# FFN stage: vector-engine clearing of the hidden pad columns and the accounting of the down-product read-out semaphore

A Trainium2 kernel in raw Bass, reviewed for correctness before it was run.

## The reference

~~~python
import jax, jax.numpy as jnp
from jax import lax
import numpy as np
D_MODEL = 1024
BATCH = 1
SEQ = 1024
DEPTH = 1
CHUNK = 64
Q_BLOCK = 128
SGU_CHUNK = 128
HEAD_DIM = 64
D_ATTN = D_MODEL // 2
N_ATTN_HEADS = D_ATTN // HEAD_DIM
D_SGU = D_MODEL // 2
SGU_GROUP_DIM = 64
N_SGU_GROUPS = D_SGU // SGU_GROUP_DIM
D_MIX = D_ATTN + D_SGU
D_IN = 3 * D_ATTN + N_ATTN_HEADS + 2 * D_SGU
D_FF = -(-8 * D_MODEL // (3 * 256)) * 256
EPS = 1e-6
def rms_norm(x, g):
    xf = x.astype(jnp.float32)
    y = xf * lax.rsqrt(jnp.mean(xf * xf, axis=-1, keepdims=True) + EPS)
    return (y * g.astype(jnp.float32)).astype(x.dtype)
def layer_norm(x, g, b):
    xf = x.astype(jnp.float32)
    mu = jnp.mean(xf, axis=-1, keepdims=True)
    xc = xf - mu
    y = xc * lax.rsqrt(jnp.mean(xc * xc, axis=-1, keepdims=True) + EPS)
    return (y * g.astype(jnp.float32) + b.astype(jnp.float32)).astype(x.dtype)
def forgetting_attention(q, k, v, log_f):
    B, S, H, Dh = q.shape
    nb = S // Q_BLOCK
    c_bhs = jnp.cumsum(log_f, axis=1).transpose(0, 2, 1)
    q_blocks = q.reshape(B, nb, Q_BLOCK, H, Dh).transpose(1, 0, 2, 3, 4)
    cq_blocks = c_bhs.reshape(B, H, nb, Q_BLOCK).transpose(2, 0, 1, 3)
    starts = jnp.arange(nb, dtype=jnp.int32) * Q_BLOCK
    key_pos = jnp.arange(S, dtype=jnp.int32)
    scale = Dh ** -0.5
    def one_block(args):
        qb, cqb, start = args
        s = jnp.einsum('bqhd,bkhd->bhqk', qb, k).astype(jnp.float32) * scale
        s = s + cqb[..., :, None] - c_bhs[..., None, :]
        q_pos = start + jnp.arange(Q_BLOCK, dtype=jnp.int32)
        causal = key_pos[None, :] <= q_pos[:, None]
        s = jnp.where(causal, s, -jnp.inf)
        p = jax.nn.softmax(s, axis=-1).astype(v.dtype)
        return jnp.einsum('bhqk,bkhd->bqhd', p, v)
    out = lax.map(one_block, (q_blocks, cq_blocks, starts))
    return out.transpose(1, 0, 2, 3, 4).reshape(B, S, H * Dh)
def spatial_gating(z, ln_g, ln_b, w_s, b_s):
    B, S, _ = z.shape
    zu, zv = jnp.split(z, 2, axis=-1)
    zv = layer_norm(zv, ln_g, ln_b)
    nc = S // SGU_CHUNK
    zv = zv.reshape(B, nc, SGU_CHUNK, N_SGU_GROUPS, SGU_GROUP_DIM)
    pos = jnp.arange(SGU_CHUNK, dtype=jnp.int32) // CHUNK
    mask = (pos[None, :] <= pos[:, None]).astype(w_s.dtype)
    w = w_s * mask[None]
    mixed = jnp.einsum('gij,bcjgd->bcigd', w, zv) + b_s.T[None, None, :, :, None]
    return zu * mixed.reshape(B, S, D_SGU)
def first_inputs(seed: int = 0) -> dict:
    key = jax.random.key(seed)
    ks = jax.random.split(key, 14)
    f32 = jnp.float32
    nrm = lambda k, shape, s: jax.random.normal(k, shape, f32) * s
    head_bias = jnp.linspace(1.0, 5.0, N_ATTN_HEADS, dtype=f32)
    return {
        'x': jax.random.normal(ks[0], (BATCH, SEQ, D_MODEL), f32),
        'mix_norm_g': 1.0 + nrm(ks[1], (DEPTH, D_MODEL), 0.05),
        'w_in': nrm(ks[2], (DEPTH, D_MODEL, D_IN), D_MODEL ** -0.5),
        'b_f': head_bias[None, :] + nrm(ks[3], (DEPTH, N_ATTN_HEADS), 0.1),
        'sgu_ln_g': 1.0 + nrm(ks[4], (DEPTH, D_SGU), 0.05),
        'sgu_ln_b': nrm(ks[5], (DEPTH, D_SGU), 0.02),
        'w_s': nrm(ks[6], (DEPTH, N_SGU_GROUPS, SGU_CHUNK, SGU_CHUNK), 0.5 * SGU_CHUNK ** -0.5),
        'b_s': 1.0 + nrm(ks[7], (DEPTH, N_SGU_GROUPS, SGU_CHUNK), 0.1),
        'out_norm_g': 1.0 + nrm(ks[8], (DEPTH, D_MIX), 0.05),
        'w_out': nrm(ks[9], (DEPTH, D_MIX, D_MODEL), D_MIX ** -0.5),
        'ffn_norm_g': 1.0 + nrm(ks[10], (DEPTH, D_MODEL), 0.05),
        'w_gate_up': nrm(ks[11], (DEPTH, D_MODEL, 2 * D_FF), D_MODEL ** -0.5),
        'w_down': nrm(ks[12], (DEPTH, D_FF, D_MODEL), D_FF ** -0.5),
        'final_norm_g': 1.0 + nrm(ks[13], (D_MODEL,), 0.05),
    }
def first_block(x, mix_norm_g, w_in, b_f, sgu_ln_g, sgu_ln_b, w_s, b_s, out_norm_g, w_out,
              ffn_norm_g, w_gate_up, w_down, final_norm_g):
    B, S, _ = x.shape
    for l in range(DEPTH):
        xn = rms_norm(x, mix_norm_g[l])
        h = xn @ w_in[l]
        q, k, v, f_logit, z = jnp.split(
            h, [D_ATTN, 2 * D_ATTN, 3 * D_ATTN, 3 * D_ATTN + N_ATTN_HEADS], axis=-1)
        q = q.reshape(B, S, N_ATTN_HEADS, HEAD_DIM)
        k = k.reshape(B, S, N_ATTN_HEADS, HEAD_DIM)
        v = v.reshape(B, S, N_ATTN_HEADS, HEAD_DIM)
        log_f = jax.nn.log_sigmoid(f_logit.astype(jnp.float32) + b_f[l].astype(jnp.float32))
        attn = forgetting_attention(q, k, v, log_f)
        sgu = spatial_gating(jax.nn.gelu(z, approximate=False),
                             sgu_ln_g[l], sgu_ln_b[l], w_s[l], b_s[l])
        merged = jnp.concatenate(
            [rms_norm(attn, out_norm_g[l, :D_ATTN]), rms_norm(sgu, out_norm_g[l, D_ATTN:])], axis=-1)
        x = x + merged @ w_out[l]
        xn = rms_norm(x, ffn_norm_g[l])
        gate, up = jnp.split(xn @ w_gate_up[l], 2, axis=-1)
        x = x + (jax.nn.silu(gate) * up) @ w_down[l]
    return rms_norm(x, final_norm_g)
D_MIX_2 = D_MODEL
SC_WIDTH = D_MIX_2 // 4
SC_GROUPS = 4
SC_KERNEL = 3
GDN_WIDTH = D_MIX_2 // 2
GDN_HEADS = 4
GDN_HEAD_DIM = GDN_WIDTH // GDN_HEADS
GDN_CONV = 4
GDN_CHUNK = 64
SB_WIDTH = D_MIX_2 - SC_WIDTH - GDN_WIDTH
SB_HEADS = 4
SB_HEAD_DIM = SB_WIDTH // SB_HEADS
SB_BLOCK = 128
D_FF_2 = 256 * ((8 * D_MODEL // 3 + 255) // 256)
FFN_CONV = 3
NORM_EPS = 1e-6
SPLIT_SIZES = (SC_WIDTH, SC_WIDTH, SC_WIDTH,
               GDN_WIDTH, GDN_WIDTH, GDN_WIDTH, GDN_WIDTH, GDN_HEADS, GDN_HEADS,
               SB_WIDTH, SB_WIDTH, SB_WIDTH)
D_IN_PROJ = 3 * SC_WIDTH + 4 * GDN_WIDTH + 2 * GDN_HEADS + 3 * SB_WIDTH
def rmsnorm(x, w):
    xf = x.astype(jnp.float32)
    y = xf * lax.rsqrt(jnp.mean(xf * xf, axis=-1, keepdims=True) + NORM_EPS) * w.astype(jnp.float32)
    return y.astype(x.dtype)
def l2norm(x):
    xf = x.astype(jnp.float32)
    return xf * lax.rsqrt(jnp.sum(xf * xf, axis=-1, keepdims=True) + NORM_EPS)
def causal_dwconv(x, w):
    K, C = w.shape
    return lax.conv_general_dilated(
        x, w[:, None, :].astype(x.dtype), window_strides=(1,), padding=[(K - 1, 0)],
        dimension_numbers=('NWC', 'WIO', 'NWC'), feature_group_count=C)
def split_columns(proj):
    points = [int(p) for p in np.cumsum(np.array(SPLIT_SIZES))[:-1]]
    return jnp.split(proj, points, axis=-1)
def gated_delta_rule_chunked(q, k, v, g, beta):
    f32 = jnp.float32
    Bsz, L, H, Dk = q.shape
    Dv = v.shape[-1]
    N = L // GDN_CHUNK
    def to_chunks(t):
        t = t.reshape((Bsz, N, GDN_CHUNK, H) + t.shape[3:])
        return jnp.moveaxis(t, 3, 1)
    q = to_chunks(q.astype(f32)) * (Dk ** -0.5)
    k = to_chunks(k.astype(f32))
    v = to_chunks(v.astype(f32))
    beta = to_chunks(beta.astype(f32))
    g = jnp.cumsum(to_chunks(g.astype(f32)), axis=-1)
    idx = jnp.arange(GDN_CHUNK)
    causal = idx[:, None] >= idx[None, :]
    strict = idx[:, None] > idx[None, :]
    decay = jnp.exp(jnp.where(causal, g[..., :, None] - g[..., None, :], -jnp.inf))
    k_beta = k * beta[..., None]
    lower = jnp.where(strict, jnp.einsum('bhncd,bhnsd->bhncs', k_beta, k) * decay, 0.0)
    lhs = lower + jnp.eye(GDN_CHUNK, dtype=f32)
    rhs = jnp.concatenate([v * beta[..., None], k_beta * jnp.exp(g)[..., None]], axis=-1)
    sol = lax.linalg.triangular_solve(lhs, rhs, left_side=True, lower=True, unit_diagonal=True)
    u, w = sol[..., :Dv], sol[..., Dv:]
    attn_intra = jnp.where(causal, jnp.einsum('bhncd,bhnsd->bhncs', q, k) * decay, 0.0)
    def step(S, inp):
        q_i, k_i, u_i, w_i, g_i, a_i = inp
        v_new = u_i - jnp.einsum('bhcd,bhde->bhce', w_i, S)
        o = jnp.einsum('bhcd,bhde->bhce', q_i * jnp.exp(g_i)[..., None], S) + \
            jnp.einsum('bhcs,bhse->bhce', a_i, v_new)
        g_last = g_i[..., -1]
        S = S * jnp.exp(g_last)[..., None, None] + \
            jnp.einsum('bhcd,bhce->bhde', k_i * jnp.exp(g_last[..., None] - g_i)[..., None], v_new)
        return S, o
    xs = tuple(jnp.moveaxis(t, 2, 0) for t in (q, k, u, w, g, attn_intra))
    S0 = jnp.zeros((Bsz, H, Dk, Dv), f32)
    _, outs = lax.scan(step, S0, xs)
    return outs.transpose(1, 0, 3, 2, 4).reshape(Bsz, L, H, Dv)
def stick_breaking_attention(q, k, v):
    L, D = q.shape[1], q.shape[-1]
    scale = D ** -0.5
    q_off = jnp.arange(SB_BLOCK)
    outs = []
    for blk in range(L // SB_BLOCK):
        start, end = blk * SB_BLOCK, (blk + 1) * SB_BLOCK
        z = jnp.einsum('bqhd,bkhd->bhqk', q[:, start:end], k[:, :end]).astype(jnp.float32) * scale
        strict = jnp.arange(end)[None, :] < (start + q_off)[:, None]
        log_beta = jax.nn.log_sigmoid(z)
        log_one_minus = jnp.where(strict, jax.nn.log_sigmoid(-z), 0.0)
        tail = lax.cumsum(log_one_minus, axis=3, reverse=True) - log_one_minus
        A = jnp.where(strict, jnp.exp(log_beta + tail), 0.0)
        outs.append(jnp.einsum('bhqk,bkhd->bqhd', A.astype(v.dtype), v[:, :end]))
    return jnp.concatenate(outs, axis=1)
def second_inputs(seed: int = 0) -> dict:
    key = jax.random.key(seed)
    ks = jax.random.split(key, 16)
    f32 = jnp.float32
    nrm = lambda k, shape: jax.random.normal(k, shape, f32)
    dt = jnp.exp(jax.random.uniform(ks[6], (DEPTH, GDN_HEADS), f32, np.log(1e-3), np.log(1e-1)))
    return {
        'x': nrm(ks[0], (BATCH, SEQ, D_MODEL)),
        'w_norm_mix': 1.0 + 0.02 * nrm(ks[1], (DEPTH, D_MODEL)),
        'w_mix_in': nrm(ks[2], (DEPTH, D_MODEL, D_IN_PROJ)) * D_MODEL ** -0.5,
        'w_sconv': nrm(ks[3], (DEPTH, SC_KERNEL, SC_WIDTH)) * SC_KERNEL ** -0.5,
        'w_gdn_conv': nrm(ks[4], (DEPTH, GDN_CONV, 3 * GDN_WIDTH)) * GDN_CONV ** -0.5,
        'gdn_a_log': jnp.log(jax.random.uniform(ks[5], (DEPTH, GDN_HEADS), f32, 1.0, 16.0)),
        'gdn_dt_bias': dt + jnp.log(-jnp.expm1(-dt)),
        'w_gdn_norm': 1.0 + 0.02 * nrm(ks[7], (DEPTH, GDN_HEAD_DIM)),
        'w_mix_out': nrm(ks[8], (DEPTH, D_MIX_2, D_MODEL)) * D_MIX_2 ** -0.5,
        'w_norm_ffn': 1.0 + 0.02 * nrm(ks[9], (DEPTH, D_MODEL)),
        'w_ffn_up': nrm(ks[10], (DEPTH, D_MODEL, 2 * D_FF_2)) * D_MODEL ** -0.5,
        'w_ffn_conv': nrm(ks[11], (DEPTH, FFN_CONV, 2 * D_FF_2)) * FFN_CONV ** -0.5,
        'w_ffn_down': nrm(ks[12], (DEPTH, D_FF_2, D_MODEL)) * D_FF_2 ** -0.5,
        'w_norm_final': 1.0 + 0.02 * nrm(ks[13], (D_MODEL,)),
    }
def second_block(x, w_norm_mix, w_mix_in, w_sconv, w_gdn_conv, gdn_a_log, gdn_dt_bias, w_gdn_norm,
              w_mix_out, w_norm_ffn, w_ffn_up, w_ffn_conv, w_ffn_down, w_norm_final):
    Bsz, L, _ = x.shape
    f32 = jnp.float32
    for l in range(DEPTH):
        h = rmsnorm(x, w_norm_mix[l])
        proj = h @ w_mix_in[l]
        (sc_b, sc_c, sc_h, gq, gk, gv, gz, ga, gb, sq, sk, sv) = split_columns(proj)
        y_sc = sc_b * causal_dwconv(sc_c * sc_h, w_sconv[l])
        qkv = jax.nn.silu(causal_dwconv(jnp.concatenate([gq, gk, gv], axis=-1), w_gdn_conv[l]))
        gq, gk, gv = jnp.split(qkv, 3, axis=-1)
        heads = lambda t: t.reshape(Bsz, L, GDN_HEADS, GDN_HEAD_DIM)
        beta = jax.nn.sigmoid(gb.astype(f32))
        g = -jnp.exp(gdn_a_log[l].astype(f32)) * jax.nn.softplus(ga.astype(f32) + gdn_dt_bias[l].astype(f32))
        o = gated_delta_rule_chunked(l2norm(heads(gq)), l2norm(heads(gk)), heads(gv), g, beta)
        o = rmsnorm(o, w_gdn_norm[l]) * jax.nn.silu(heads(gz).astype(f32))
        y_gdn = o.reshape(Bsz, L, GDN_WIDTH).astype(x.dtype)
        sb_heads = lambda t: t.reshape(Bsz, L, SB_HEADS, SB_HEAD_DIM)
        y_sb = stick_breaking_attention(sb_heads(sq), sb_heads(sk), sb_heads(sv)).reshape(Bsz, L, SB_WIDTH)
        x = x + jnp.concatenate([y_sc, y_gdn, y_sb], axis=-1) @ w_mix_out[l]
        h = rmsnorm(x, w_norm_ffn[l])
        u = causal_dwconv(h @ w_ffn_up[l], w_ffn_conv[l])
        gate, val = jnp.split(u, 2, axis=-1)
        x = x + (jax.nn.silu(gate) * val) @ w_ffn_down[l]
    return rmsnorm(x, w_norm_final)
def setup_inputs(seed=0):
    out = dict(first_inputs(seed))
    for name, value in second_inputs(seed + 1).items():
        if name != "x":
            out[name + "_2"] = value
    return out
def reference(
    x, mix_norm_g, w_in, b_f, sgu_ln_g, sgu_ln_b, w_s, b_s, out_norm_g, w_out, ffn_norm_g,
    w_gate_up, w_down, final_norm_g, w_norm_mix_2, w_mix_in_2, w_sconv_2, w_gdn_conv_2,
    gdn_a_log_2, gdn_dt_bias_2, w_gdn_norm_2, w_mix_out_2, w_norm_ffn_2, w_ffn_up_2,
    w_ffn_conv_2, w_ffn_down_2, w_norm_final_2,
):
    x = first_block(
        x, mix_norm_g, w_in, b_f, sgu_ln_g, sgu_ln_b, w_s, b_s, out_norm_g, w_out, ffn_norm_g,
        w_gate_up, w_down, final_norm_g,
    )
    return second_block(
        x, w_norm_mix_2, w_mix_in_2, w_sconv_2, w_gdn_conv_2, gdn_a_log_2, gdn_dt_bias_2,
        w_gdn_norm_2, w_mix_out_2, w_norm_ffn_2, w_ffn_up_2, w_ffn_conv_2, w_ffn_down_2,
        w_norm_final_2,
    )
_drawn_inputs = setup_inputs
def setup_inputs(seed=0):
    import zlib
    import numpy as np
    out = dict(_drawn_inputs(seed))
    spreads = {}
    factors = {'sgu_ln_g': 3.972,
     'sgu_ln_b': 8.0,
     'w_gdn_norm_2': 8.0,
     'w_norm_ffn_2': 4.312,
     'w_norm_final_2': 2.784}
    for name, (base, spread) in spreads.items():
        noise = np.random.default_rng([zlib.crc32(name.encode()), seed]).standard_normal(out[name].shape)
        drawn = base * np.exp(spread * noise) if base else spread * noise
        out[name] = __import__('jax').numpy.asarray(drawn.astype(out[name].dtype))
    for name, factor in factors.items():
        out[name] = (out[name] * factor).astype(out[name].dtype)
    return out
~~~

## The kernel before

This version passed the check below.

Parts that the change does not touch are left out, as marked.

~~~python
from contextlib import ExitStack
import concourse.bass as bass
from concourse import mybir
ALU = mybir.AluOpType
ACT = mybir.ActivationFunctionType
AX = mybir.AxisListType.X
F32 = mybir.dt.float32
F32R = mybir.dt.float32r
P = 128
S = 1024
D = 1024
NT = S // P
KD = D // P
HALF = 512
NB = 8
EPS = 1e-6
NEG = -1e30
KB = 1024
BASE = 17 * KB
RING = 4
FF = 2816
FI = FF // 256
HA = 8
DH = 64
D_IN = 2568
class Machine:
    pass
def setup(nc, ctx, a):
# ... lines 29 to 31 left out
    m.psum = [ctx.enter_context(nc.psum_tensor(f"bank{b}", [P, HALF], F32)) for b in range(NB)]
# ... lines 33 to 43 left out
    m.loaded = [ctx.enter_context(nc.semaphore(f"slice_loaded{u}")) for u in range(RING)]
    m.hi_done = ctx.enter_context(nc.semaphore("slice_hi_done"))
    m.split = ctx.enter_context(nc.semaphore("slice_split"))
    m.used = ctx.enter_context(nc.semaphore("slice_used"))
    m.slices = 0
    m.norms = m.turns = 0
    m.sem = lambda name: ctx.enter_context(nc.semaphore(name))
# ... lines 51 to 57 left out
    m.norm_lo = m.sem("norm_lo")
    m.dve_step = m.sem("dve_step")
    m.act_step = m.sem("act_step")
    m.dve_steps = m.act_steps = 0
    return m
ROW = {"mix_norm_g": 0, "out_norm_g": 8, "ffn_norm_g": 16, "w_norm_mix_2": 24, "w_norm_ffn_2": 32,
       "b_s": 40, "w_sconv_2": 48, "w_gdn_conv_2": 54, "w_gdn_norm_2": 102}
ROWS1 = 103
COL_FFC = ROWS1
# ... lines 67 to 100 left out
def in_turn(m, eng, name):
    sem = m.dve_step if name == "dve" else m.act_step
    def step(ins):
        if name == "dve":
            m.dve_steps += 1
            n = m.dve_steps
        else:
            m.act_steps += 1
# ... lines 109 to 365 left out
def mix1_stage(m, attn, gated, zu, zv, v, q, k_, csum, w_sT):
# ... lines 367 to 373 left out
    NU = len(units)
# ... lines 375 to 380 left out
    with nc.Block() as block:
# ... lines 382 to 420 left out
                if i >= 4:
                    pe.wait_ge(ptd, bank1(u))
                if u:
                    pe.wait_ge(outd, u)
                for j in range(i + 1):
                    mm = pe.matmul(m.psum[6][:, 64 * (u % 2):64 * (u % 2) + 64], pt[:, u % 2, j, :],
                                   v[:, j, h * DH:(h + 1) * DH], start=j == 0, stop=j == i)
                mm.then_inc(pv, 1)
            scores(0)
            for u in range(NU):
                if u + 1 < NU:
                    scores(u + 1)
                turn(u)
                if u:
                    values(u - 1)
            values(NU - 1)
        @block.vector
        def _(dve):
            for g in range(8):
                dve.wait_ge(sgu, g + 1)
                dve.scalar_tensor_tensor(gated[:, :, g * 64:(g + 1) * 64],
                                         m.psum[g][:, :].rearrange("p (c d) -> p c d", c=NT),
                                         m.cols[:, ROW["b_s"] + g:ROW["b_s"] + g + 1],
                                         zu[:, :, g * 64:(g + 1) * 64], ALU.add, ALU.mult).then_inc(sgu_out, 1)
            def score(u):
                h, i = units[u]
                if i == 0:
                    for c in range(2):
                        dve.wait_ge(cbp, 2 * h + c + 1)
                        dve.tensor_copy(cb[:, c * HALF:(c + 1) * HALF], m.psum[7][:, :]).then_inc(cbs, 1)
                    dve.wait_ge(cbs, 2 * h + 2)
                    dve.tensor_tensor(cbd[:, :, :], cb[:, :].rearrange("p (t n) -> p t n", n=P),
                                      m.causal[:, :].unsqueeze(1).to_broadcast([P, NT, P]), ALU.add).then_inc(m.dve_step, 1)
                    m.dve_steps += 1
                    dve.wait_ge(m.dve_step, m.dve_steps)
                s = u % 2
                dve.wait_ge(qk, u + 1)
                if u >= 2:
                    dve.wait_ge(turned, u - 1)
                c0, d0 = i // 4, (i % 4) * P
                first = m0 if i else mx
                ins = dve.tensor_tensor_reduce(sc[:, s, i * P:(i + 1) * P], m.psum[2 * s + c0][:, d0:d0 + P],
                                               cbd[:, i, :], 1.0, NEG * 10, ALU.add, ALU.max, first[:, u:u + 1])
                ins.then_inc(mxs, 1)
                nmx[0] += 1
                dve.wait_ge(mxs, nmx[0])
                parts = [(c, min(i * P, c + HALF)) for c in range(0, i * P, HALF)]
                for n, (c, e) in enumerate(parts):
                    src = m0 if n == 0 else mx2
                    dst = mx if n == len(parts) - 1 else mx2
                    ins = dve.tensor_tensor_reduce(sc[:, s, c:e], m.psum[2 * s + c // HALF][:, 0:e - c],
                                                   cb[:, c:e], 1.0, src[:, u:u + 1], ALU.add, ALU.max, dst[:, u:u + 1])
                    ins.then_inc(mxs, 1)
                    nmx[0] += 1
                    dve.wait_ge(mxs, nmx[0])
                dve.tensor_scalar(nm[:, u:u + 1], mx[:, u:u + 1], -1.0, None, ALU.mult).then_inc(scored, 1)
            def second_bank(u):
                h, i = units[u]
                if i >= 4:
                    dve.wait_ge(turned, u + 1)
                    if u >= 2:
                        dve.wait_ge(pv, u - 1)
                    dve.tensor_copy(pt[:, u % 2, 4:i + 1, :],
                                    m.psum[5][:, 0:(i - 3) * P].rearrange("p (j n) -> p j n", n=P)).then_inc(ptd, 1)
            def out(u):
                h, i = units[u]
                dve.wait_ge(expd, u + 1)
                step(dve.reciprocal(rl[:, u:u + 1], ls[:, u:u + 1]))
                dve.wait_ge(pv, u + 1)
                dve.tensor_scalar(attn[:, i, h * DH:(h + 1) * DH], m.psum[6][:, 64 * (u % 2):64 * (u % 2) + 64],
                                  rl[:, u:u + 1], None, ALU.mult).then_inc(outd, 1)
            step = in_turn(m, dve, "dve")
            nmx = [0]
            mx2 = m.at("max1", [P, 64], 57.25)
            score(0)
            for u in range(NU):
                if u + 1 < NU:
                    score(u + 1)
                second_bank(u)
                if u:
                    out(u - 1)
            out(NU - 1)
        @block.scalar
        def _(act):
            def turned_probs(u):
                h, i = units[u]
                act.wait_ge(turned, u + 1)
                if u >= 2:
                    act.wait_ge(pv, u - 1)
                n = min(i + 1, 4)
                act.activation(pt[:, u % 2, 0:n, :], m.psum[4][:, 0:n * P].rearrange("p (j n) -> p j n", n=P),
                               ACT.Copy).then_inc(pta, 1)
            for u in range(NU):
                h, i = units[u]
                act.wait_ge(scored, u + 1)
                act.activation(sc[:, u % 2, 0:(i + 1) * P], sc[:, u % 2, 0:(i + 1) * P], ACT.Exp,
                               bias=nm[:, u:u + 1], accum_out=ls[:, u:u + 1]).then_inc(expd, 1)
                if u:
                    turned_probs(u - 1)
            turned_probs(NU - 1)
def out_proj_stage(m, w, x_sb, load_x=None):
    nc = m.nc
    base, c0 = m.slices, m.chunks
    n = m.chunks
    evac = m.sem(f"out_evac{n}")
    in_x = m.sem(f"out_x{n}") if load_x is not None else None
    with nc.Block() as block:
        @block.sync
        def _(sp):
            for c in range(2):
                load_slices(m, sp, base, 8 * c, 8, lambda j, u: (
                    m.w_raw[:, u, :], w[bass.ds((j * RING + u) * P, P), c * HALF:(c + 1) * HALF]))
                if c == 0 and load_x is not None:
                    for t in range(NT):
                        sp.dma_start(x_sb[:, t, :], load_x[t * P:(t + 1) * P, :]).then_inc(in_x, 16)
        @block.gpsimd
        def _(pool):
            split_slices(m, pool, base, 16)
        @block.tensor
        def _(pe):
            for c in range(2):
                chunk_products(m, pe, base + 8 * c, c0 + c, True,
                               (lambda b: pe.wait_ge(evac, 8 * (c - 1) + b + 1)) if c else None)
        @block.vector
        def _(dve):
            if load_x is not None:
                dve.wait_ge(in_x, 16 * NT)
            for c in range(2):
                for b in range(NB):
                    wait_chunk_bank(m, dve, base + 8 * c, c0 + c, b)
                    xs = x_sb[:, b, c * HALF:(c + 1) * HALF]
                    dve.tensor_tensor(xs, m.psum[b][:, :], xs, ALU.add).then_inc(evac, 1)
    m.slices += 16
    m.chunks += 2
def ffn_stage(m, w_up, w_down, x_sb, conv):
    nc = m.nc
    base, c0, tag = m.slices, m.chunks, "_conv" if conv else ""
    PAD = 2
    raw = m.at("hidden_raw" + tag, [P, 4, PAD + S], 152)
    hid_hi = m.at("hidden_hi" + tag, [P, 2, S], 169, F32R)
    hid_lo = m.at("hidden_lo" + tag, [P, 2, S], 177, F32R)
    mix = m.at("hidden" + tag, [P, 4, S], 0)
    up_v = w_up.rearrange("k (s n) -> k s n", s=2)
    ev_a, ev_d, dn_done, dn_ev = (m.sem(n + tag) for n in ("gate_read", "up_read", "down_done", "down_read"))
    hid, hid_a, acted, sig, tap = (m.sem(n + tag) for n in ("hidden_done", "hidden_hi_done", "hidden_prod", "silu_done", "tap_done"))
    GU, DN = 8, 4
    with nc.Block() as block:
        @block.sync
        def _(sp):
            def up_slices(first, i):
                for k in range(GU):
                    u, n = k % RING, first + k
                    sp.wait_ge(m.split, n + 1 - RING)
                    sp.dma_start(m.w_raw[:, u, :].rearrange("p (s n) -> p s n", s=2),
                                 up_v[k * P:(k + 1) * P, :, bass.ds(i * 256, 256)]).then_inc(m.loaded[u], 16)
            def down_slices(first, i):
                for u in range(DN):
                    sp.wait_ge(m.split, first + u + 1 - RING)
                    sp.dma_start(m.w_raw[:, u, :], w_down[bass.ds(i * 256 + (u % 2) * P, P),
                                                          (u // 2) * HALF:(u // 2 + 1) * HALF]).then_inc(m.loaded[u], 16)
            up_slices(base, 0)
            with sp.Fori(0, FI - 1) as i:
                up_slices(base + GU + 12 * i, i + 1)
                down_slices(base + 2 * GU + 12 * i, i)
            down_slices(base + GU + 12 * (FI - 1), FI - 1)
        @block.gpsimd
        def _(pool):
            split_slices(m, pool, base, 12 * FI)
        @block.tensor
        def _(pe):
            def up(first, wait_bank):
                for k in range(KD):
                    u = k % RING
                    pe.wait_ge(m.split, first + k + 1)
                    for b in range(NB):
                        if k == 0 and wait_bank is not None:
                            wait_bank(b)
                        h, j, s = b // 4, (b // 2) % 2, b % 2
                        col, tok = slice((2 * s + j) * P, (2 * s + j + 1) * P), slice(h * HALF, (h + 1) * HALF)
                        pe.matmul(m.psum[b][:, :], m.w_hi[:, u, col], m.xt_hi[:, k, tok], start=k == 0, stop=False)
                        pe.matmul(m.psum[b][:, :], m.w_hi[:, u, col], m.xt_lo[:, k, tok], start=False, stop=False)
                        mm = pe.matmul(m.psum[b][:, :], m.w_lo[:, u, col], m.xt_hi[:, k, tok],
                                       start=False, stop=k == KD - 1)
                        if b == NB - 1:
                            mm.then_inc(m.used, 1)
                        elif k == KD - 1:
                            mm.then_inc(m.bank_done, 1)
            def down(first, i, last):
                for nh in range(2):
                    for t in range(NT):
                        if nh == 0:
                            if t == 0:
                                pe.wait_ge(m.split, first + 2)
                            if t in (0, 4):
                                pe.wait_ge(hid, 4 * i + 2 * (t // 4) + 2)
                            if not last:
                                pe.wait_ge(ev_d if t % 2 else ev_a, 4 * (i + 1) + t // 2 + 1)
                        else:
                            if t == 0:
                                pe.wait_ge(m.split, first + 4)
                            pe.wait_ge(dn_ev, 16 * i + t + 1)
                        for j in range(2):
                            u, tok = 2 * nh + j, slice(t * P, (t + 1) * P)
                            pe.matmul(m.psum[t][:, :], hid_hi[:, j, tok], m.w_hi[:, u, :], start=j == 0, stop=False)
                            pe.matmul(m.psum[t][:, :], hid_lo[:, j, tok], m.w_hi[:, u, :], start=False, stop=False)
                            mm = pe.matmul(m.psum[t][:, :], hid_hi[:, j, tok], m.w_lo[:, u, :], start=False, stop=j == 1)
                            if t == NT - 1 and j == 0:
                                mm.then_inc(m.used, 1)
                        mm.then_inc(m.used if t == NT - 1 else dn_done, 1)
            up(base, None)
            with pe.Fori(0, FI - 1) as i:
                def wait_bank(b):
                    pe.wait_ge(ev_d if b % 2 else ev_a, 4 * i + b // 2 + 1)
                    pe.wait_ge(dn_ev, 16 * i)
                up(base + GU + 12 * i, wait_bank)
                down(base + 2 * GU + 12 * i, i, False)
            down(base + GU + 12 * (FI - 1), FI - 1, True)
        def bank_full(eng, first, i, b):
            if b == NB - 1:
                eng.wait_ge(m.used, first + GU)
            else:
                eng.wait_ge(m.bank_done, 7 * (c0 + i) + b + 1)
        def weights_of(i, c, tap_):
            return m.cols[:, bass.ds(COL_FFC + 44 * tap_ + 22 * (c // 2) + c % 2 + 2 * i, 1)]
        @block.scalar
        def _(act):
            def read_gate(first, i):
                for q_ in range(4):
                    h, j = q_ // 2, q_ % 2
                    bank_full(act, first, i, 2 * q_)
                    act.activation(raw[:, j, PAD + h * HALF:PAD + (h + 1) * HALF], m.psum[2 * q_][:, :],
                                   ACT.Copy if conv else ACT.Silu).then_inc(ev_a, 1)
            def finish(i):
                if conv:
                    act.wait_ge(ev_a, 4 * i + 4)
                    act.wait_ge(ev_d, 4 * i + 4)
                    for c in range(4):
                        act.activation(mix[:, c, :], raw[:, c, PAD:PAD + S], ACT.Identity,
                                       scale=weights_of(i, c, 2)).then_inc(tap, 1)
                    for c in range(2):
                        act.wait_ge(acted, 4 * i + c + 1)
                        act.activation(mix[:, c, :], mix[:, c, :], ACT.Silu).then_inc(sig, 1)
                for q_ in range(4):
                    h, j = q_ // 2, q_ % 2
                    tok = slice(h * HALF, (h + 1) * HALF)
                    act.wait_ge(hid_a, 4 * i + q_ + 1)
                    act.activation(hid_hi[:, j, tok], mix[:, j, tok], ACT.Copy).then_inc(sig2, 1)
            sig2 = m.sem("hidden_rounded" + tag)
            m.sig2 = sig2
            read_gate(base, 0)
            finish(0)
            with act.Fori(1, FI) as i:
                act.wait_ge(hid, 4 * i)
                read_gate(base + GU + 12 * (i - 1), i)
                finish(i)
        @block.vector
        def _(dve):
            sig2 = m.sig2
            if conv:
                dve.memset(raw[:, :, 0:PAD], 0.0).then_inc(m.dve_step, 1)
                m.dve_steps += 1
                dve.wait_ge(m.dve_step, m.dve_steps)
            def read_up(first, i):
                for q_ in range(4):
                    h, j = q_ // 2, q_ % 2
                    bank_full(dve, first, i, 2 * q_ + 1)
                    dve.tensor_copy(raw[:, 2 + j, PAD + h * HALF:PAD + (h + 1) * HALF],
                                    m.psum[2 * q_ + 1][:, :]).then_inc(ev_d, 1)
            def finish(i):
                if conv:
                    for n, c in enumerate((0, 1, 2, 3)):
                        dve.wait_ge(tap, 4 * i + n + 1)
                        for back in (1, 2):
                            ins = dve.scalar_tensor_tensor(mix[:, c, :], raw[:, c, PAD - back:PAD - back + S],
                                                           weights_of(i, c, 2 - back), mix[:, c, :],
                                                           ALU.mult, ALU.add)
                            if back == 1:
                                ins.then_inc(mid, 1)
                                dve.wait_ge(mid, 4 * i + n + 1)
                        ins.then_inc(acted, 1)
                    dve.wait_ge(acted, 4 * i + 4)
                    dve.wait_ge(sig, 2 * i + 2)
                else:
                    dve.wait_ge(ev_a, 4 * i + 4)
                    dve.wait_ge(ev_d, 4 * i + 4)
                for q_ in range(4):
                    h, j = q_ // 2, q_ % 2
                    tok = slice(h * HALF, (h + 1) * HALF)
                    pad = slice(PAD + h * HALF, PAD + (h + 1) * HALF)
                    g_, u_ = (mix[:, j, tok], mix[:, 2 + j, tok]) if conv else (raw[:, j, pad], raw[:, 2 + j, pad])
                    dve.tensor_tensor(mix[:, j, tok], g_, u_, ALU.mult).then_inc(hid_a, 1)
                for q_ in range(4):
                    h, j = q_ // 2, q_ % 2
                    tok = slice(h * HALF, (h + 1) * HALF)
                    dve.wait_ge(sig2, 4 * i + q_ + 1)
                    dve.tensor_tensor(hid_lo[:, j, tok], mix[:, j, tok], hid_hi[:, j, tok].bitcast(F32),
                                      ALU.subtract).then_inc(hid, 1)
            def read_down(first, i):
                for nh in range(2):
                    for t in range(NT):
                        if t == NT - 1:
                            dve.wait_ge(m.used, first + 2 * nh + 2)
                        else:
                            dve.wait_ge(dn_done, 14 * i + 7 * nh + t + 1)
                        xs = x_sb[:, t, nh * HALF:(nh + 1) * HALF]
                        dve.tensor_tensor(xs, m.psum[t][:, :], xs, ALU.add).then_inc(dn_ev, 1)
            mid = m.sem("tap_mid" + tag)
            read_up(base, 0)
            finish(0)
            with dve.Fori(0, FI - 1) as i:
                read_up(base + GU + 12 * i, i + 1)
                read_down(base + 2 * GU + 12 * i, i)
                finish(i + 1)
            read_down(base + GU + 12 * (FI - 1), FI - 1)
    m.slices += 12 * FI
    m.chunks += FI
HG = 4
def proj2_stage(m, sc, qkv, gz, sqk, sv, ab):
    nc, a = m.nc, m.a
    base, c0 = m.slices, m.chunks
    w = a["w_mix_in_2"][0]
    wf = m.at("w_ab", [P, KD, 8], 196)
    wf_hi, wf_lo = m.at("w_ab_hi", [P, KD, 8], 196.25, F32R), m.at("w_ab_lo", [P, KD, 8], 196.5, F32R)
    conv = m.at("conv", [P, 2, S], 184)
    in_small, evac, f_split, f_done, f_evac = (m.sem(n) for n in ("in_ab", "p2_evac", "ab_split", "ab_done", "ab_evac"))
    prod, last_tap, older, acted, sdone = (m.sem(n) for n in ("sc_prod", "last_tap", "older_taps", "conv_act", "sc_done"))
    two = [m.sem(f"piece_loaded{u}") for u in range(RING)]
    pieces = [[(0, 512)], [(512, 512)], [(1024, 512)], [(1536, 512)], [(2048, 256), (3336, 256)],
              [(2304, 512)], [(2824, 512)]]
    NC = len(pieces)
    jobs = {1: [("s", 0), ("s", 1), ("g", 0), ("g", 1)], 2: [("g", i) for i in range(2, 6)],
            3: [("g", i) for i in range(6, 10)], 4: [("g", 10), ("g", 11)]}
    order = [job for c in range(NC) for job in jobs.get(c, [])]
    def place(c, n):
        i = 4 * c + n
        if i < 6:
            return sc[:, i, :]
        if c < 5 and i < 18:
            return qkv[:, i - 6, :]
        return sv[:, n - 2, :] if c == 4 else sqk[:, n, :]
    with nc.Block() as block:
        @block.sync
        def _(sp):
            sp.dma_start(wf[:, :, :], w[:, 2816:2824].rearrange("(k p) n -> p k n", p=P)).then_inc(in_small, 16)
            for c in range(NC):
                if len(pieces[c]) == 1:
                    col = pieces[c][0][0]
                    load_slices(m, sp, base, 8 * c, 8, lambda j, u: (
                        m.w_raw[:, u, :], w[bass.ds((j * RING + u) * P, P), col:col + HALF]))
                else:
                    for k in range(KD):
                        u = k % RING
                        sp.wait_ge(m.split, base + 8 * c + k + 1 - RING)
                        (c1, n1), (c2, n2) = pieces[c]
                        sp.dma_start(m.w_raw[:, u, 0:n1], w[k * P:(k + 1) * P, c1:c1 + n1]).then_inc(two[u], 16)
                        sp.dma_start(m.w_raw[:, u, n1:HALF], w[k * P:(k + 1) * P, c2:c2 + n2]).then_inc(m.loaded[u], 16)
            sp.wait_ge(in_small, 16)
        @block.gpsimd
        def _(pool):
            pool.wait_ge(in_small, 16)
            pool.tensor_tensor(wf_hi[:, :, :], wf[:, :, :], m.zero[:, 0:1].unsqueeze(2).to_broadcast([P, KD, 8]),
                               ALU.add).then_inc(f_split, 1)
            pool.wait_ge(f_split, 1)
            pool.tensor_tensor(wf_lo[:, :, :], wf[:, :, :], wf_hi[:, :, :].bitcast(F32), ALU.subtract).then_inc(f_split, 1)
            split_slices(m, pool, base, 32)
            for k in range(KD):
                pool.wait_ge(two[k % RING], 16 * (k // RING + 1))
                if k % RING == RING - 1:
                    split_slices(m, pool, base + 32 + k - RING + 1, RING)
            split_slices(m, pool, base + 40, 16)
        @block.tensor
        def _(pe):
            pe.wait_ge(f_split, 2)
            for h in range(2):
                tok = slice(h * HALF, (h + 1) * HALF)
                for k in range(KD):
                    pe.matmul(m.psum[h][0:8, :], wf_hi[:, k, :], m.xt_hi[:, k, tok], start=k == 0, stop=False)
                    pe.matmul(m.psum[h][0:8, :], wf_hi[:, k, :], m.xt_lo[:, k, tok], start=False, stop=False)
                    mm = pe.matmul(m.psum[h][0:8, :], wf_lo[:, k, :], m.xt_hi[:, k, tok], start=False, stop=k == KD - 1)
                mm.then_inc(f_done, 1)
            for c in range(NC):
                def wait_bank(b):
                    if c == 0 and b < 2:
                        pe.wait_ge(f_evac, b + 1)
                    if c >= 1:
                        pe.wait_ge(evac, 8 * (c - 1) + b + 1)
                chunk_products(m, pe, base + 8 * c, c0 + c, c == 5, wait_bank)
        def source(job):
            kind, i = job
            return sc[:, 2 + i, :] if kind == "s" else qkv[:, i, :]
        def tap(job, n):
            kind, i = job
            col = ROW["w_sconv_2"] + 2 * (2 - n) + i if kind == "s" else ROW["w_gdn_conv_2"] + 12 * (3 - n) + i
            return m.cols[:, col:col + 1]
        @block.scalar
        def _(act):
            for h in range(2):
                act.wait_ge(f_done, h + 1)
                act.activation(ab[:, h * HALF:(h + 1) * HALF], m.psum[h][0:8, :], ACT.Copy).then_inc(f_evac, 1)
            def finish(x):
                act.wait_ge(older, x + 1)
                if order[x][0] == "g":
                    act.activation(source(order[x]), conv[:, x % 2, :], ACT.Silu).then_inc(acted, 1)
            x = 0
            for c in range(NC):
                for b in range(NB):
                    wait_chunk_bank(m, act, base + 8 * c, c0 + c, b)
                    h, n = b // 4, b % 4
                    if c == 5:
                        dst = gz[:, b, :]
                    else:
                        dst = place(c, n)[:, h * HALF:(h + 1) * HALF]
                    if c == 6 and b == 0:
                        act.wait_ge(sdone, 2)
                    act.activation(dst, m.psum[b][:, :], ACT.Copy,
                                   scale=SBD ** -0.5 if c == 6 and n < 2 else 1.0).then_inc(evac, 1)
                for job in jobs.get(c, []):
                    act.wait_ge(evac, 8 * (c + 1))
                    if job[0] == "s":
                        act.wait_ge(prod, job[1] + 1)
                    if x >= 2:
                        if order[x - 2][0] == "g":
                            act.wait_ge(acted, sum(o[0] == "g" for o in order[:x - 1]))
                        else:
                            act.wait_ge(sdone, order[x - 2][1] + 1)
                    n = 0
                    act.activation(conv[:, x % 2, :], source(job), ACT.Identity, scale=tap(job, 0)).then_inc(last_tap, 1)
                    if x:
                        finish(x - 1)
                    x += 1
                if c == 4:
                    finish(x - 1)
        @block.vector
        def _(dve):
            step = in_turn(m, dve, "dve")
            for i in range(2):
                dve.wait_ge(evac, 16)
                dve.tensor_tensor(sc[:, 2 + i, :], sc[:, 2 + i, :], sc[:, 4 + i, :], ALU.mult).then_inc(prod, 1)
            dve.wait_ge(prod, 2)
            for x, job in enumerate(order):
                dve.wait_ge(last_tap, x + 1)
                taps = 2 if job[0] == "s" else 3
                for n in range(1, taps + 1):
                    y = conv[:, x % 2, n:S]
                    ins = dve.scalar_tensor_tensor(y, source(job)[:, 0:S - n], tap(job, n), y, ALU.mult, ALU.add)
                    if n < taps:
                        step(ins)
                ins.then_inc(older, 1)
                if job[0] == "s":
                    dve.wait_ge(older, x + 1)
                    y = sc[:, job[1], :]
                    dve.tensor_tensor(y, y, conv[:, x % 2, :], ALU.mult).then_inc(sdone, 1)
    m.slices += 8 * NC
    m.chunks += NC
SBD = 64
def nth(events, h, name):
    return len(events) * h + events.index(name) + 1
def delta_stage(m, q_, k_, v_, ab, t_at):
    nc, a = m.nc, m.a
    at = m.at
    a_t, kd, elast = t_at["a_t"], t_at["kd"], t_at["elast"]
    X, XT, LT, T1, ke, vb = (at(n, [P, NT, P], 64 + 4 * i) for i, n in enumerate(("X", "XT", "LT", "T1", "ke", "vb")))
    LM = [at("LM0", [P, NT, P], 88), at("LM1", [P, NT, P], 92)]
# ... lines 884 to 895 left out
    LEV = range(1, 7)
    MADE = 30
    PE_EV = ["g", "gb", "ssq", "ssk", "kt", "vt", "kk", "kq"] + [
        f"{n}{j}{g}" for j in LEV for g in (0, 1) for n in (("t", "x", "xt") if j < 6 else ("t", "xt"))] + ["w0", "w1", "u0", "u1"]
    DVE_EV = ["gcopy", "gbcopy", "ktcopy", "ssc", "r", "b", "ea", "elt", "el", "ke", "vb", "kd", "LT", "X1", "a_t", "qe"] + [
        f"{n}{j}{g}" for j in LEV for g in (0, 1) for n in (("x", "xt") if j < 6 else ("xt",))] + ["w0", "w1"]
    ACT_EV = ["sqq", "sqk", "lnq", "lnk", "sqt", "lns", "ex", "er1", "ea", "elt", "el"] + [
        f"t{j}{g}" for j in LEV for g in (0, 1)] + ["u0", "u1"]
    POOL_EV = [f"m{j}" for j in LEV]
# ... lines 905 to 916 left out
    with nc.Block() as block:
# ... lines 918 to 1009 left out
        def _(dve):
# ... lines 1011 to 1023 left out
            step(dve.tensor_copy(gbt[:, :, 4:8], m.psum[0][:, 64:128].rearrange("p (c n) -> p c n", n=8)[:, :, 4:8]))
            m.dve_steps_cols = m.dve_steps
            step(dve.tensor_tensor(gbt[:, :, 0:4], gbt[:, :, 4:8], gct[:, :, 0:4], ALU.add))
            dve.wait_ge(made, MADE)
# ... lines 1028 to 1099 left out
        def _(pe):
# ... lines 1101 to 1106 left out
            mm.then_inc(turned, 1)
            pe.wait_ge(m.dve_step, m.dve_steps_cols)
            for h in range(HG):
                if h:
# ... lines 1111 to 1224 left out
def stick_stage(m, sqk, sv, y):
# ... lines 1226 to 1231 left out
    DN = 16
# ... lines 1233 to 1410 left out
def program(m, out):
# ... lines 1412 to 1431 left out
    x_dram = m.nc.dram_tensor("x_between", [S, D], F32, kind="Internal").ap()
# ... lines 1433 to 1455 left out
_INS = ["x", "mix_norm_g", "w_in", "b_f", "sgu_ln_g", "sgu_ln_b", "w_s", "b_s", "out_norm_g", "w_out", "ffn_norm_g",
# ... lines 1457 to 1459 left out
def kernel(**inputs):
# ... lines 1461 to 1466 left out
    for name in _INS:
        arr = _np.ascontiguousarray(inputs[name])
        arrays[f"in_{name}_dram"] = arr
        args[name] = nc.dram_tensor(f"in_{name}_dram", arr.shape, _mybir.dt.from_np(arr.dtype), kind="ExternalInput").ap()
    out = nc.dram_tensor("out_0_dram", (1, S, D), _mybir.dt.float32, kind="ExternalOutput").ap()
# ... lines 1472 to 1475 left out
~~~

## The change

The two-column pad in front of each row of the hidden buffer is now cleared in both FFN stages, with and without the convolution. The clear signals the stage's own `dn_ev` semaphore instead of the shared `m.dve_step` counter, so the stage no longer touches that shared count. Every tensor-engine wait on `dn_ev` is raised by one to allow for the extra increment at the start.

~~~diff
--- before.py
+++ after.py
@@ -617,9 +617,9 @@
                                 pe.wait_ge(ev_d if t % 2 else ev_a, 4 * (i + 1) + t // 2 + 1)
                         else:
                             if t == 0:
                                 pe.wait_ge(m.split, first + 4)
-                            pe.wait_ge(dn_ev, 16 * i + t + 1)
+                            pe.wait_ge(dn_ev, 16 * i + t + 2)
                         for j in range(2):
                             u, tok = 2 * nh + j, slice(t * P, (t + 1) * P)
                             pe.matmul(m.psum[t][:, :], hid_hi[:, j, tok], m.w_hi[:, u, :], start=j == 0, stop=False)
                             pe.matmul(m.psum[t][:, :], hid_lo[:, j, tok], m.w_hi[:, u, :], start=False, stop=False)
@@ -630,9 +630,9 @@
             up(base, None)
             with pe.Fori(0, FI - 1) as i:
                 def wait_bank(b):
                     pe.wait_ge(ev_d if b % 2 else ev_a, 4 * i + b // 2 + 1)
-                    pe.wait_ge(dn_ev, 16 * i)
+                    pe.wait_ge(dn_ev, 16 * i + 1)
                 up(base + GU + 12 * i, wait_bank)
                 down(base + 2 * GU + 12 * i, i, False)
             down(base + GU + 12 * (FI - 1), FI - 1, True)
         def bank_full(eng, first, i, b):
@@ -675,12 +675,10 @@
                 finish(i)
         @block.vector
         def _(dve):
             sig2 = m.sig2
-            if conv:
-                dve.memset(raw[:, :, 0:PAD], 0.0).then_inc(m.dve_step, 1)
-                m.dve_steps += 1
-                dve.wait_ge(m.dve_step, m.dve_steps)
+            dve.memset(raw[:, :, 0:PAD], 0.0).then_inc(dn_ev, 1)
+            dve.wait_ge(dn_ev, 1)
             def read_up(first, i):
                 for q_ in range(4):
                     h, j = q_ // 2, q_ % 2
                     bank_full(dve, first, i, 2 * q_ + 1)
~~~

## The check

The check is the build for the chip, then a run in the instruction-level simulator with its race detector on. The run must end, and the outputs must be finite and agree with the reference within bounds. The ways it can end:

A. it passes
B. a data race: two accesses to the same memory (SBUF, PSUM or DRAM) that nothing orders, a PSUM bank conflict among them
C. a semaphore race: a wait that different increments can meet, or an increment or clear that is not ordered with a wait and can change what the wait sees
D. deadlock or hang: instructions wait on each other for ever, whether the build finds the cycle, the simulator stops, or the run times out
E. NaN or inf turns up in an output or on the way
F. wrong values: finite, but they differ from the reference by more than the check allows
G. a read of memory that was never written or still holds another tile's data, or an access out of bounds
H. the build refuses the kernel: no space, an operand or instruction that the hardware rules do not allow, or a check of the builder such as low-precision accumulation
I. the chip stops the program with an error

## The review, before the run

**Count of `dn_ev`.** This is the riskiest part, because one extra increment shifts every later threshold.

- The increments all come from the vector engine, in program order. There is one from `dve.memset(raw[:, :, 0:PAD], 0.0).then_inc(dn_ev, 1)`, then 16 for each `read_down`.
- After bank t of half nh in trip i the value is 1 + 16i + 8nh + t + 1.
- The second-half wait in `down` needs bank t of half 0 read, which is 16i + t + 2. The code has `pe.wait_ge(dn_ev, 16 * i + t + 2)`, so it is exact. For i = 0, t = 0 it is 2, which the memset alone cannot meet. For i = 10, t = 7 it is 169, and the final value is 177.
- `wait_bank` in trip i needs all earlier `read_down` calls finished, which is 1 + 16i. The code has `pe.wait_ge(dn_ev, 16 * i + 1)`, so it is exact. At i = 1 it is 17, the value after the last read of trip 0.
- The semaphore is created per stage through the tag, so the two FFN calls do not share a count. `dn_ev` has no other wait in this function beyond the new `dve.wait_ge(dn_ev, 1)`.

An old threshold left in place would have let the second half overwrite a bank one read early. Both tensor-engine uses are updated, so that fault is absent.

**First half of `down`.** It has no `dn_ev` wait. Inside the loop, `wait_bank` and the gate/up read counts cover its banks. In the last call, `hid` covers them: `finish(FI - 1)` follows `read_down(FI - 2)` on the vector engine. This is unchanged.

**Deadlock.** At i = 0 the tensor engine used to wait for 0 and now waits for 1. The memset is the first vector instruction of the block and waits for nothing, so this wait is always met. The vector wait for 1 follows its own increment.

**Semaphore race.** One engine makes all increments. The vector engine waits for the first before it issues any other, so only the memset can meet the threshold of 1. The same increment-and-wait pattern on one engine already exists with `mid`.

**Shared `m.dve_step`.** The hardware increment and the Python `m.dve_steps += 1` are removed together, so later `in_turn` thresholds still match. `m.dve_steps_cols` is captured in the delta stage and is not disturbed.

**Pad write and read in the conv stage.** The taps read `raw[:, c, PAD - back:PAD - back + S]`, which includes the pad, on the same engine after `dve.wait_ge(dn_ev, 1)`. The pad is never written again, so it stays zero for all 11 trips.

**New memset in the plain stage.**
- `raw` is [P, 4, 1026] fp32 at offset 152 KB. It spans 16416 bytes and ends near 168.03 KB, below `hid_hi` at 169.
- The pads are 8 bytes at the start of each 4104-byte row. The rest of each row was already written here, so no live tensor can sit in those gaps.
- Scalar-engine writes start at column `PAD`, so the bytes are disjoint. The conv stage already ran the same unordered pair cleanly.
- The memset has no wait on the previous stage. `up(base, None)` likewise writes banks and reads `xt_hi` with no wait on the previous stage, so the block boundary must already order stages.
- The plain stage never reads the pad.

**Build.** The memset has the shape, dtype and engine already accepted in the conv stage. On the tensor engine the loop expressions run from 16i+1 to 16i+9 instead of 16i to 16i+8, so there are nine distinct values either way.

**Numerics.** No arithmetic changes. Zeros in an unread pad cannot affect the first FFN.

The place that deserves the least trust is the unguarded memset at the start of the plain stage. It is the only new memory access, and its safety rests on the block boundary and on the layout at 152 KB.

A 95%, B 1.5%, C 1.5%, D 0.5%, E 0.2%, F 0.5%, G 0.3%, H 0.4%, I 0.1%

Forecast: A.

## The result

The version passed the check.

## Which parts matter

Each of these was run through the same check:

- the change without its part at lines 621 to 621 (from `pe.wait_ge(dn_ev, 16 * i + t + 1)`) of the kernel before: failed with a data race ("PsumBankConflict: PSUM bank conflict (core 0): PE WRITE(bank0) and the earlier DVE READ(bank0) both use PSUM bank 0, partitions 0-31, and nothing orders them: the earlier instruction is DVE instruction #724 and engine PE is only synchronized with DVE instructions through #723. Two engines may not access one 2048-byte PSUM bank within the same 32-partition quadrant at the same time, reads included and whether or not their bytes overlap (here partitions 0-127 on DVE and 0-127 on PE): the bank is one single-ported RAM per partition and the hardware does not")
- the change without its part at lines 634 to 634 (from `pe.wait_ge(dn_ev, 16 * i)`) of the kernel before: failed with a data race ("PsumBankConflict: PSUM bank conflict (core 0): PE WRITE(bank7) and the earlier DVE READ(bank7) both use PSUM bank 7, partitions 0-31, and nothing orders them: the earlier instruction is DVE instruction #739 and engine PE is only synchronized with DVE instructions through #738. Two engines may not access one 2048-byte PSUM bank within the same 32-partition quadrant at the same time, reads included and whether or not their bytes overlap (here partitions 0-127 on DVE and 0-127 on PE): the bank is one single-ported RAM per partition and the hardware does not")
- the change without its part at lines 679 to 682 (from `if conv:`) of the kernel before: deadlocked ("DeadlockException: Deadlock detected! / simulate(): machine quiescent with 13 timeline(s) still parked — deadlock: /   core 0 I-15283: parked on SemWait { wait: SyncWait { sync_type: semaphore, id: 105, ant_name: Some("slice_split"), wait_mode: sem_ge_reg, wait_value: None, wait_reg: Some("SP_tmp_5570") }, receive_overhead_ns: 0 }")

## Why

The change adds one increment to `dn_ev` before the loops and raises every tensor-engine wait on it by one. All increments come from the vector engine in program order: one from the memset, then 16 per `read_down`. After bank t of half nh in trip i the value is 16i + 8nh + t + 2, and it ends at 1 + 16·11 = 177.

**Second half of `down`.** Half 1 may write bank t only after the vector engine has read bank t of half 0, which happens at value 16i + t + 2. The new line `pe.wait_ge(dn_ev, 16 * i + t + 2)` asks for exactly that. With the old `+ 1`, the memset alone meets the first wait at i = 0, t = 0. The run without this part failed that way: a PSUM bank conflict on bank 0, with the tensor engine ordered after the vector engine only through #723 and the read at #724.

**`up` inside the loop.** It reuses all eight banks, so every earlier `read_down` must be finished, which is 16i + 1. The new `pe.wait_ge(dn_ev, 16 * i + 1)` is exact.
- With the old `16 * i`, the last read of the trip before, bank 7 of half 1, is not covered for any i ≥ 1.
- `wait_bank` also waits on `ev_d`, but in vector-engine order `read_up(..., i + 1)` stands before `read_down(..., i)`. That count therefore says nothing about the down read.
- The run without this part failed with a conflict on bank 7, one instruction short (#738 against #739).
- 739 − 724 = 15 is the distance from the first to the last of the 16 reads in one `read_down`, if the numbering counts only those reads there. Which trip it was is not shown.

**The increment itself.** The memset now runs in both stages. The run without this part kept the raised waits but lost the increment, and it deadlocked. The code gives a cycle.
- On the tensor engine, `up(base, None)` comes first. Then the first loop trip's `wait_bank` asks for `dn_ev` ≥ 1, ahead of the products of that `up`.
- On the vector engine, the first `dn_ev` increment would stand in `read_down`, behind `read_up(base + GU + 12 * i, i + 1)`, which waits for those same products.
- So the tensor engine waits for an increment that the vector engine can reach only after the tensor engine has gone on.
- The printed line names only one of 13 parked timelines, a wait on `slice_split`. That fits a feeder stalled behind the tensor engine but does not itself name this cycle.

With the change whole, the memset is the first vector instruction of the block and waits for nothing, so the first threshold is always met.

**Wait of 1 on the vector engine.** `dve.wait_ge(dn_ev, 1)` comes before every other increment, so only the memset can meet it. In the conv stage it also orders the zeroed pad before the tap reads `raw[:, c, PAD - back:PAD - back + S]`. What happens without that wait is not run.

**Shared counter.** The hardware increment of `m.dve_step` and the line `m.dve_steps += 1` go together, so later thresholds from `in_turn` still match. Removing only one of the two is not run.

**New memset in the plain stage.** It writes two columns that the plain stage never reads, and scalar-engine writes start at `PAD`. `raw` ends near 168.03 KB, below `hid_hi` at 169. The full pass, with the race detector on, shows no conflict there. What earlier stages keep at 152 KB is in lines left out, so that part rests on the pass alone.

The evidence does not show any gain from the change.

## On a chip

The simulator pass does not show a run on a chip. By the Trainium skill's PSUM page, two engines accessing one bank and quadrant at the same time are not arbitrated there but raise an error, and the colliding reads mostly return wrong data, so the exact thresholds matter as much on the chip. By its VectorE page, a read directly after a write on that engine is not made safe by order alone. In the conv stage `dve.wait_ge(dn_ev, 1)` orders the pad. The four copies of `read_up(base, 0)` also stand between the memset and the first tap, and the page reports that one instruction in between removed the stale read in its measurement.

## The review in hindsight

The forecast of A was right. The deciding step was writing the semaphore as a formula, "After bank t of half nh in trip i the value is 1 + 16i + 8nh + t + 1", and checking both tensor-engine waits against it for exactness.

The review predicted that an old threshold "would have let the second half overwrite a bank one read early". The run without that part confirmed it on bank 0. It noticed that the wait at i = 0 went from 0 to 1 and closed it by the memset's place at the head of the block. The run with the increment missing shows why that mattered.

One step is looser than it sounds: "no live tensor can sit in those gaps". The first row's pad lies at the very start of `raw`, so it is not enclosed by bytes of `raw` that the stage already wrote. The pass covers it, not that argument; a block boundary would order earlier stages but would not protect a tensor still needed later.

The review named the plain-stage memset as the least trusted place. The runs put the weight on the three parts of the count instead, though the review did treat that count as the riskiest item and worked it out first.

## What to carry to other kernels

When an increment is added to a semaphore that guards buffer reuse, write its value as a formula over all trips and check every wait on it, the trivial first-trip wait included. A threshold one too low showed up as a PSUM bank conflict on a bank whose read the wait no longer covered. A missing increment turned a wait that was always met into a deadlock. Check also whether any other semaphore in the same place covers the gap: here `ev_d` did not, because its increment stands before the down reads.
